# A change to a kernel

A Trainium2 kernel in raw Bass. Each change is traced through the code before it is run; then its result is given, and at the end why.

## The inputs

From the reference program:

~~~python
D_MODEL = 1024
BATCH = 1
SEQ = 512
DEPTH = 1
MIX_WIDTH = D_MODEL
MOBA_HEADS = 4
MOBA_WIDTH = MIX_WIDTH // 4
MOBA_DH = MOBA_WIDTH // MOBA_HEADS
MOBA_BLOCK = 256
MOBA_TOPK = 3
MOBA_Q_CHUNK = 16
MLSTM_HEADS = 4
MLSTM_WIDTH = MIX_WIDTH // 2
MLSTM_DV = MLSTM_WIDTH // MLSTM_HEADS
MLSTM_DQK = MLSTM_DV // 2
MLSTM_CHUNK = 64
MLSTM_CONV = 4
NSA_HEADS = 4
NSA_WIDTH = MIX_WIDTH - MOBA_WIDTH - MLSTM_WIDTH
NSA_DH = NSA_WIDTH // NSA_HEADS
NSA_CMP_LEN = 32
NSA_CMP_STRIDE = 16
NSA_CMP_HIDDEN = 256
NSA_SEL_BLOCK = 64
NSA_TOPN = 8
NSA_WINDOW = 512
NSA_Q_CHUNK = 64
D_FF = 4 * D_MODEL
NORM_EPS = 1e-6
NEG_INF = -1e30
IN_SPLITS = (
    MOBA_WIDTH, MOBA_WIDTH, MOBA_WIDTH,
    MLSTM_HEADS * MLSTM_DQK, MLSTM_HEADS * MLSTM_DQK,
    MLSTM_WIDTH, MLSTM_WIDTH,
    MLSTM_HEADS, MLSTM_HEADS,
    NSA_WIDTH,
    NSA_DH, NSA_DH, NSA_DH, NSA_DH, NSA_DH, NSA_DH,
    3 * NSA_HEADS,
)
D_IN = sum(IN_SPLITS)
kernel_name = 'hybrid_moba_mlstm_nsa_trunk'
def setup_inputs(seed: int = 0) -> dict:
    key = jax.random.key(seed)
    ks = jax.random.split(key, 14)
    f32 = jnp.float32
    def normal(k, shape, scale):
        return jax.random.normal(k, shape, f32) * scale
    qk_width = 2 * MLSTM_HEADS * MLSTM_DQK
    i_bias = normal(ks[5], (DEPTH, MLSTM_HEADS), 0.1)
    f_bias = jnp.linspace(3.0, 6.0, MLSTM_HEADS, dtype=f32)[None, :] + normal(ks[6], (DEPTH, MLSTM_HEADS), 0.1)
    return {
        'x': normal(ks[0], (BATCH, SEQ, D_MODEL), 1.0),
        'norm_g': 1.0 + normal(ks[1], (DEPTH, 4, D_MODEL), 0.02),
        'w_in': normal(ks[2], (DEPTH, D_MODEL, D_IN), D_MODEL ** -0.5),
        'mlstm_conv_w': normal(ks[3], (DEPTH, MLSTM_CONV, qk_width), MLSTM_CONV ** -0.5),
        'mlstm_conv_b': normal(ks[4], (DEPTH, qk_width), 0.02),
        'mlstm_gate_b': jnp.stack([i_bias, f_bias], axis=1),
        'nsa_cmp_pe': normal(ks[7], (DEPTH, 2, NSA_CMP_LEN, NSA_DH), 0.02),
        'nsa_cmp_w1': normal(ks[8], (DEPTH, 2, NSA_CMP_LEN * NSA_DH, NSA_CMP_HIDDEN), (NSA_CMP_LEN * NSA_DH) ** -0.5),
        'nsa_cmp_w2': normal(ks[9], (DEPTH, 2, NSA_CMP_HIDDEN, NSA_DH), NSA_CMP_HIDDEN ** -0.5),
        'head_g': 1.0 + normal(ks[10], (DEPTH, MIX_WIDTH), 0.02),
        'w_out': normal(ks[11], (DEPTH, MIX_WIDTH, D_MODEL), MIX_WIDTH ** -0.5),
        'w_mlp1': normal(ks[12], (DEPTH, D_MODEL, D_FF), D_MODEL ** -0.5),
        'w_mlp2': normal(ks[13], (DEPTH, D_FF, D_MODEL), D_FF ** -0.5),
    }
def setup_inputs(seed=0):
    import zlib
    import numpy as np
    out = dict(_drawn_inputs(seed))
    spreads = {}
    factors = {'mlstm_conv_b': 7.032, 'nsa_cmp_pe': 5.116, 'head_g': 3.844}
    for name, (base, spread) in spreads.items():
        noise = np.random.default_rng([zlib.crc32(name.encode()), seed]).standard_normal(out[name].shape)
        drawn = base * np.exp(spread * noise) if base else spread * noise
        out[name] = jnp.asarray(drawn.astype(out[name].dtype))
    for name, factor in factors.items():
        out[name] = (out[name] * factor).astype(out[name].dtype)
    return out
~~~

## The kernel

This version passes the check below. Parts that the changes do not touch are left out, as marked.

~~~python
from contextlib import ExitStack
import concourse.bass as bass
from concourse import mybir
ALU = mybir.AluOpType
ACT = mybir.ActivationFunctionType
AX = mybir.AxisListType
F32 = mybir.dt.float32
F32R = mybir.dt.float32r
BF16 = mybir.dt.bfloat16
I32 = mybir.dt.int32
P = 128
SEQ = 512
D = 1024
NT = SEQ // P
# ... lines 15 to 17 left out
HEADS = 4
FF = 4 * D
EPS = 1e-6
NEG = -1e30
CMP_STRIDE, CMP_LEN, CMP_HID = 16, 32, 256
NCMP = (SEQ - CMP_LEN) // CMP_STRIDE + 1
NP_ = NCMP + 1
MQ, MK, MV, LQ, LK, LV, LO, LI, LF, NQ, KC, VC, KSL, VSL, KWN, VWN, NG, DIN = (
    0, 256, 512, 768, 1024, 1280, 1792, 2304, 2308, 2312, 2568, 2632, 2696, 2760, 2824, 2888, 2952, 2964)
BV, BS, BW, BG, BI, BF, BN = 0, 256, 320, 384, 396, 400, 404
CHUNK = 2048
RAW = 2
# ... lines 30 to 44 stand in the diff
CHUNK_ORDER = [*range(C_MQ), C_CMP + 2, C_CMP + 3, *range(C_MQ, C_CMP + 2), *range(C_WO, C_MLP)]
CMP_BANK = [7, 0]
N_NSA = 4
NU = NT * len(PAIRS)
ML_UNITS = [(p, i) for p in range(2) for i in range(NT)]
ML_BANK = [2, 0]
S_BANK = [2, 3, 0, 1, 7]
O_BANK = [6, 6, 6, 6, 6, 7]
WO_BANK = [0, 6, 2, 4]
YT_BANK = [1, 2, 3, 2, 4, 5, 3, 2]
CT_S, CO_S = 1, (3, 6)
# ... lines 56 to 63 left out
TH, LAST = SEQ // 2, NB - 1
# ... lines 65 to 80 left out
SLOT = {s: n for n, s in enumerate(SLOTS)}
SLOT0 = C_MLP - (C_WO - C_CMP)
# ... lines 83 to 86 left out
def ring_slot(c):
    return c % 3 if c < C_CMP else [1, 2, 0, 3][(c - C_WO) % 4]
def ring_previous(c):
    if C_WO <= c < C_WO + 3:
        return [C_MQ, C_MK, C_NQ][c - C_WO]
    return c - 3 if c < C_CMP else c - 4
def raw_slot(c):
    return {C_CMP + 2: 2, C_CMP + 3: 3}.get(c, c % RAW)
def split_no(c):
    return c if c < C_CMP else c - (C_WO - C_CMP)
def build(nc, x, norm_g, w_in, conv_w, conv_b, gate_b, cmp_pe, cmp_w1, cmp_w2, head_g, w_out, w1, w2, out):
    ctx = ExitStack()
    with ctx:
        base = (nc.sbuf_base + 63) // 64 * 64
        cursor = [base]
        def at(name, shape, dt, offset):
            return nc.alloc_sbuf_tensor_at(name, shape, dt, offset=offset)
        def put(name, shape, dt):
            size = 2 if dt == BF16 else 4
            for d in shape[1:]:
                size *= d
            size = (size + 63) // 64 * 64
            cursor[0] += size
            return at(name, shape, dt, cursor[0] - size)
        raw = [put(f"raw{r}", [P, CHUNK], F32) for r in range(RAW)]
        ring_h = [put(f"ring_h{r}", [P, CHUNK], F32R) for r in range(3)]
        ring_l = [put(f"ring_l{r}", [P, CHUNK], F32R) for r in range(3)]
        o_xt = cursor[0]
        xT_h = put("xT_h", [P, NC, SEQ], F32R)
        xT_l = put("xT_l", [P, NC, SEQ], F32R)
        W = at("W", [P, 2, NT, NT + 1, P], F32, o_xt)
        pT = at("pT", [P, 2, NT, NT + 1, P], F32, o_xt)
        nq_st = at("nq_st", [P, HEADS, SEQ], F32R, o_xt + 20480)
        nk_st = at("nk_st", [P, 2, SEQ], F32R, o_xt + 28672)
        xres = put("xres", [P, NT, D], F32)
        gain_a = put("gain_a", [P, D], F32)
        ident = put("ident", [P, P], F32)
        zero1 = put("zero1", [P, 1], F32)
        eps1 = put("eps1", [P, 1], F32)
        stat = put("stat", [P, 256], F32)
        o_dead = cursor[0]
        identb = put("identb", [P, P], BF16)
        mask_s = put("mask_s", [P, P], BF16)
        mask_c = put("mask_c", [P, NT, 2, NP_], BF16)
        vis = put("vis", [P, NT], F32)
# ... lines 132 to 151 left out
        sel = at("sel", [HEADS, HEADS, P], F32R, o_cg)
        o_a = cursor[0]
        lv1 = at("lv1", [P, NT, HEADS, DV + 1], F32, o_a)
        qkT = at("qkT", [P, 4, SEQ], F32, o_a + 8320)
        ring_h.append(at("ring_h3", [P, CHUNK], F32R, o_a))
        ring_l.append(at("ring_l3", [P, CHUNK], F32R, o_a + 8320))
        y = at("y", [P, NT, D], F32, o_a + 16512)
        o_m = o_a + 32896
        mqT = at("mqT", [P, 2, SEQ], F32, o_m)
        mkT = at("mkT", [P, 2, SEQ], F32, o_m + 4096)
        nqT = at("nqT", [P, 2, SEQ], F32, o_m + 8192)
        gain_b = at("gain_b", [P, D], F32, o_m + 8192)
        mq_lo, mk_lo = at("mq_lo", [P, 2, SEQ], F32R, o_m), at("mk_lo", [P, 2, SEQ], F32R, o_m + 4096)
        nk_lo = at("nk_lo", [P, 2, SEQ], F32R, o_m + 12288)
        kselT = at("kselT", [P, SEQ], F32, o_m + 12288)
        kwinT = at("kwinT", [P, SEQ], F32, o_m + 14336)
        zB = at("zB", [P, NT, BN], F32, o_m + 16384)
        hid = at("hid", [P, NT, HEADS, DV + 1], F32, o_m + 22848)
        mq_st = at("mq_st", [P, HEADS, SEQ], F32R, o_m + 22848)
        o_p = o_m + 31104
        probs = at("probs", [P, 3, SEQ], F32, o_p)
        probsT = at("probsT", [P, 3, SEQ], F32, o_p + 6144)
        sig = at("sig", [P, 2, SEQ], F32, o_p)
        oT = at("oT", [P, SEQ], F32, o_p + 6144)
# ... lines 176 to 182 left out
        raw += [at("raw2", [P, CHUNK], F32, o_p), at("raw3", [P, CHUNK], F32, o_m + 22848)]
        work = at("work", [P, SEQ], F32, o_p + 8192)
        ysq = at("ysq", [P, SEQ], F32, o_p + 10240)
        junk = at("junk", [P, D], F32, o_p + 8192)
        o_r = o_p + 12288
        g_row = at("g_row", [HEADS, 3, SEQ], F32, o_r)
        m_split = at("m_split", [HEADS, 2, SEQ], F32R, o_r)
        nq_lo = at("nq_lo", [P, 2, SEQ], F32R, o_r)
        mk_st = [at("mk_st0", [P, 2, SEQ], F32R, o_m + 8192), at("mk_st1", [P, 2, SEQ], F32R, o_r)]
        mk_odd = [at("mk_odd0", [P, SEQ], F32R, o_cg), at("mk_odd1", [P, SEQ], F32R, o_r + 4096)]
# ... lines 193 to 203 left out
        last_h = at("last_h", [P, FB, SEQ], F32R, o_xt)
        last_l = at("last_l", [P, FB, SEQ], F32R, o_xt + 16384)
        yg = at("yg", [P, NT, D // 2], F32, o_a - 8192)
        gained = at("gained", [P, 2, SEQ], F32, o_m + 45056)
# ... lines 208 to 210 left out
        ps = ctx.enter_context(nc.psum_tensor("ps", [P, 8, 512], F32))
        SS_X, SS_ML, SS_NSA, SS_MB, SS_O, SS_X1, SS_Y = 0, 4, 20, 36, 52, 56, 60
        R_X, R_ML, R_NSA, R_MB, R_O, R_X1, R_Y = 68, 72, 88, 104, 120, 124, 128
        NMAX, RSUM, WK, ROOT = 132, 180, 228, 244
        BASE = 4
        def half_rows(m):
            return slice(DH * m, DH * m + DH)
        def mk_low(p, m):
            return mk_odd[p][:] if m else mk_lo[:, p]
        def rsum(u, m):
            return RSUM + 2 * u + m
        def block_of(grid_, odd, i, j):
            if odd:
                return grid_[:, i, j, :]
            up = slice(i.start + 1, i.stop + 1) if isinstance(i, slice) else i + 1
            return grid_[:, j, up, :]
        def sem(name):
            return ctx.enter_context(nc.semaphore(name))
        x_in = [sem(f"x_in{t}") for t in range(NT)]
        small_in = sem("small_in")
        gain0_in, g_cols_t, g_cols_ready, ones_set = sem("gain0_in"), sem("g_cols_t"), sem("g_cols_ready"), sem("ones_set")
        first_t, first_used, xf_ready = sem("first_t"), sem("first_used"), sem("xf_ready")
        diag_ready, row_done, xn_ready, x_scaled = sem("diag_ready"), sem("row_done"), sem("xn_ready"), sem("x_scaled")
        x1_half, row1_done, x_row_ready = sem("x1_half"), sem("row1_done"), sem("x_row_ready")
        x1_gained, held_set = sem("x1_gained"), sem("held_set")
        lv_half = [sem("lv_half0"), sem("lv_half1")]
        hi_first, x_rstd = sem("hi_first"), sem("x_rstd")
        gain1_in, gain2_in, gain3_in = sem("gain1_in"), sem("gain2_in"), sem("gain3_in")
        raw_in = [sem(f"raw_in{r}") for r in range(RAW + 2)]
        nq_hi, nq_lo_ready, nk_hi, nk_lo_ready = (sem(n) for n in ("nq_hi", "nq_lo_ready", "nk_hi", "nk_lo_ready"))
# ... lines 241 to 243 left out
        dup_in = sem("dup_in")
# ... lines 245 to 254 left out
        job_done = sem("job_done")
        read_v, read_a = sem("read_v"), sem("read_a")
# ... lines 257 to 269 left out
        ml_s, ml_p, ml_o, ml_used, ml_ss = sem("ml_s"), sem("ml_p"), sem("ml_o"), sem("ml_used"), sem("ml_ss")
# ... lines 271 to 286 left out
        def reads(n):
            return (read_v if READER[n] == "v" else read_a), READER[:n + 1].count(READER[n])
        def released(c):
            inside = [C_LV, C_B, C_LO, C_WO, C_WO + 1]
            if c in inside:
                return part_used, inside.index(c) + 1
            if c < C_WO:
                return job_done, {C_B + 1: J_B + 4, C_LQ: J_CONV + 2, C_LK: J_CONV + 4, C_LO + 1: J_LO + 4,
                                  C_KVS: J_KS + 1, C_NQ: J_NQ + 2, C_LV + 1: J_LV + 4, C_MQ: J_MQ + 2,
                                  C_MK: J_MK + 2}[c]
            return wo_done, {C_WO + 2: 7, C_WO + 3: 8}[c]
        def slot_free(n):
            if n < 8:
                return released(C_WO + n // 2)
# ... lines 301 to 330 left out
        def chunk_parts(c):
# ... lines 332 to 343 left out
            if c < C_CMP:
                return 256, [((0, 256), kn({C_LQ: LQ, C_LK: LK, C_NQ: NQ, C_MQ: MQ, C_MK: MK}[c], 256))]
            if c < C_WO:
# ... lines 347 to 349 left out
            kset, half = divmod(c - C_WO, 2)
# ... lines 351 to 362 left out
        def _(sp):
            def load_chunk(c):
# ... lines 365 to 368 left out
                elif C_WO <= c < C_WO + RAW:
                    sp.wait_ge(cmp_used, c - C_WO + 1)
                elif c >= RAW:
                    sp.wait_ge(lo_done, split_no(c - RAW) + 1)
                    if c - RAW in SHARED and raw_slot(c) < RAW:
                        sp.wait_ge(lo_first, SHARED.index(c - RAW) + 1)
                    if c == 2:
                        sp.wait_ge(first_used, 1)
                    if c == 3:
                        sp.wait_ge(job_done, J_LV + 1)
# ... lines 379 to 381 left out
                for j, ((n0, n), src) in enumerate(parts):
                    if C_CMP <= c < C_WO:
                        dst = view[DH * j:DH * j + DH, :, :]
                    elif C_WO <= c:
# ... lines 386 to 391 left out
            def load_lv(q, half):
                view, src = grid(raw[q], C_LV + q), chunk_parts(C_LV + q)[1][0][1]
                k = slice(2 * half, 2 * half + 2)
# ... lines 395 to 415 left out
            for c in CHUNK_ORDER[3:]:
                if c == C_WO:
                    sp.wait_ge(hn_ready, NT - 2)
                    sp.dma_start(gain_a[:], norm_g[0, 1:2, :].to_broadcast([P, D])).then_inc(gain1_in, 16)
                if c == C_WO + 2:
# ... lines 421 to 473 left out
            for t in range(NT - 1):
                for k, half in enumerate((1, 0)):
# ... lines 476 to 487 left out
        def _(pool):
            nc.gpsimd.memset(ident[:], 0.0).then_inc(consts, 1)
            pool.wait_ge(consts, 1)
            nc.gpsimd.affine_select(out=ident[:], in_=ident[:], compare_op=ALU.not_equal, fill=1.0, base=0,
# ... lines 492 to 496 left out
            nc.gpsimd.memset(sel[:].bitcast(F32), 0.0).then_inc(consts, 1)
            nc.gpsimd.memset(zero1[:], 0.0).then_inc(consts, 1)
            pool.wait_ge(consts, 8)
            nc.gpsimd.affine_select(out=identb[:], in_=identb[:], compare_op=ALU.not_equal, fill=1.0, base=0,
                                    pattern=[[-1, P]], channel_multiplier=1).then_inc(consts, 1)
            nc.gpsimd.affine_select(out=mask_s[:], in_=mask_s[:], compare_op=ALU.is_ge, fill=NEG, base=0,
                                    pattern=[[-1, P]], channel_multiplier=1).then_inc(consts, 1)
            nc.gpsimd.affine_select(out=mask_c[:], in_=mask_c[:], compare_op=ALU.is_ge, fill=NEG,
                                    base=1 - CMP_LEN, pattern=[[P, NT], [0, 2], [-CMP_STRIDE, NP_]],
                                    channel_multiplier=1).then_inc(consts, 1)
            nc.gpsimd.affine_select(out=vis[:], in_=vis[:], compare_op=ALU.is_ge, fill=0.0,
                                    base=1 - CMP_LEN, pattern=[[P, NT]],
                                    channel_multiplier=1).then_inc(consts, 1)
            nc.gpsimd.affine_select(out=sel[:], in_=sel[:].bitcast(F32), compare_op=ALU.not_equal, fill=1.0, base=0,
                                    pattern=[[-1, HEADS], [0, P]], channel_multiplier=1).then_inc(consts, 1)
            def low_half(c):
# ... lines 513 to 515 left out
                step = SEQ if c >= C_WO else n - n0
                for a in range(n0, n, step):
                    last = nc.gpsimd.tensor_tensor(ring_l[r][:, a:a + step], raw[c % RAW][:, a:a + step],
                                                   ring_h[r][:, a:a + step].bitcast(F32), ALU.subtract)
                last.then_inc(lo_done, 1)
            for c in (C_LV, C_LV + 1):
                for half in range(2):
# ... lines 523 to 525 left out
                        pool.wait_ge(hi_first, split_no(c) + 1)
                    n = slice(1024 * half, 1024 * half + 1024)
                    last = nc.gpsimd.tensor_tensor(ring_l[c][:, n], raw[c][:, n], ring_h[c][:, n].bitcast(F32), ALU.subtract)
                last.then_inc(lo_done, 1)
            for c in range(2, C_CMP):
                low_half(c)
            def nq_low(h):
                r = half_rows(h % 2)
                pool.wait_ge(nq_hi, h + 1)
                nc.gpsimd.tensor_tensor(nq_lo[r, h // 2, :], nqT[r, h // 2, :], nq_st[r, h, :].bitcast(F32),
                                        ALU.subtract).then_inc(nq_lo_ready, 1)
                pool.wait_ge(nq_lo_ready, h + 1)
            for h in range(HEADS):
                if h == 2:
                    pool.wait_ge(job_done, J_MB + HEADS)
                    pool.wait_ge(w_ready, 2)
                    nq_low(0)
                    nq_low(1)
                pool.wait_ge(w_exp, h + 1)
                for i in range(NT):
                    last = nc.gpsimd.affine_select(out=block_of(W[:, h // 2], h % 2, i, i), in_=block_of(W[:, h // 2], h % 2, i, i), compare_op=ALU.is_ge,
                                                   fill=0.0, base=0, pattern=[[1, P]], channel_multiplier=-1)
                last.then_inc(w_ready, 1)
            pool.wait_ge(w_ready, HEADS)
            nq_low(2)
            nq_low(3)
            low_half(C_WO)
            low_half(C_WO + 1)
            def moba_low(n):
                kind, h = MB_ORDER[n]
                p, m = divmod(h, 2)
                r = half_rows(m)
                if kind == "k":
                    pool.wait_ge(mk_hi, h + 1)
                    if h == 1:
# ... lines 561 to 570 left out
            pool.wait_ge(lo_done, split_no(C_WO) + 2)
# ... lines 572 to 586 left out
            low_half(C_WO + 2)
            low_half(C_WO + 3)
# ... lines 589 to 599 left out
                                        ALU.subtract).then_inc(lo_done, 1)
            pool.wait_ge(gain3_in, 16)
            for t in range(NT):
                pool.wait_ge(acc_ready, PER_STRASSEN * LAST + 2 * t + 1)
                if t < NT - 1:
                    nc.gpsimd.tensor_tensor(yg[:, t, :], y[:, t, 0:512], gain_a[:, 0:512], ALU.mult).then_inc(yg_ready, 1)
                else:
                    nc.gpsimd.tensor_tensor(yg[:, t, 0:own], y[:, t, 0:own], gain_a[:, 0:own], ALU.mult).then_inc(own_gained, 1)
            pool.wait_ge(own_scaled, 1)
            nc.gpsimd.tensor_tensor(xres[:, NT - 1, 0:own], yg[:, NT - 1, 0:own], xres[:, NT - 1, 0:own], ALU.add).then_inc(pool_res, 1)
        @block.scalar
        def _(act):
            def high_half(c):
                act.wait_ge(raw_in[c % RAW], raw_full(c))
                if c == C_WO + 3:
                    act.wait_ge(ml_o, len(ML_UNITS))
                elif c >= 3:
                    act.wait_ge(*released(ring_previous(c)))
                n, r = size(c), ring_slot(c)
                nc.scalar.activation(ring_h[r][:, 0:n], raw[c % RAW][:, 0:n], ACT.Copy).then_inc(hi_done, 1)
            act.wait_ge(eps_set, 1)
            nc.scalar.activation(stat[:, ROOT + 8:ROOT + 9], eps1[:], ACT.Sqrt)
            def root(ss, r, beside=eps1[:]):
                nc.scalar.activation(stat[:, r:r + 1], stat[:, ss:ss + 1], ACT.Sqrt, scale=1.0 / D,
                                     bias=beside).then_inc(root_done, 1)
            def x_root(t):
                act.wait_ge(x_in[t], 16)
                nc.scalar.activation(junk[:], xres[:, t, :], ACT.Square,
# ... lines 628 to 630 left out
            def lv_high(q, half):
                act.wait_ge(raw_in[q] if half else lv_half[q], 16)
                n = slice(1024 * half, 1024 * half + 1024)
                nc.scalar.activation(ring_h[q][:, n], raw[q][:, n], ACT.Copy).then_inc(hi_done if half else hi_first, 1)
            def x_scale(t):
                act.wait_ge(x_rstd, t + 1)
                nc.scalar.activation(y[:, t, :], xres[:, t, :], ACT.Copy, scale=stat[:, R_X + t:R_X + t + 1]).then_inc(hn_ready, 1)
            def x_diag(t):
                act.wait_ge(x_rstd, t + 1)
                nc.scalar.activation(rstd_diag[:, t, :], ident[:], ACT.Copy, scale=stat[:, R_X + t:R_X + t + 1]).then_inc(diag_ready, 1)
            def x_high(t):
                for b in range(2):
# ... lines 643 to 646 left out
                    nc.scalar.activation(xT_h[:, 4 * b:4 * b + 4, t * P:(t + 1) * P],
                                         ps[:, X_BANK[t] + b, :].rearrange("p (c q) -> p c q", c=4),
                                         ACT.Copy).then_inc(xh_ready, 1)
# ... lines 650 to 670 left out
            def conv_linear(n):
                act.wait_ge(job_done, J_CONV + n + 1)
                if n == 0:
                    act.wait_ge(params_ready, 1)
                nc.scalar.activation(qkT[:, n, :], ps[:, (J_CONV + n) % 8, :], ACT.Identity,
# ... lines 676 to 686 left out
            act.wait_ge(*reads(J_B + NT - 1))
            nc.scalar.activation(gt[:], zB[:, :, BG:BG + 12], ACT.Sigmoid).then_inc(gates_ready, 1)
            high_half(8)
            for t in range(NT):
                act.wait_ge(job_done, J_LO + t + 1)
                nc.scalar.activation(y[:, t, 256:768], ps[:, (J_LO + t) % 8, :], ACT.Sigmoid).then_inc(read_a, 1)
            high_half(9)
            act.wait_ge(job_done, J_LF + 1)
            nc.scalar.activation(g_row[:, 0, :], ps[0:HEADS, J_LF % 8, :], ACT.Abs, bias=gb[:, 1:2]).then_inc(lf_step, 1)
# ... lines 696 to 699 left out
            act.wait_ge(job_done, J_KV + 1)
            act.wait_ge(params_ready, 2)
            nc.scalar.activation(blk[:, :, NCMP], peT[:], ACT.Copy).then_inc(blk_ready, 1)
            for a in range(2):
                src = ps[:, J_KV % 8, :].rearrange("p (n b) -> p b n", b=16)[:, :, a:a + NCMP]
                last = nc.scalar.activation(blk[:, 16 * a:16 * a + 16, 0:NCMP], src, ACT.Copy)
                last.then_inc(read_a if a else blk_ready, 1)
            act.wait_ge(job_done, J_KS + 1)
            nc.scalar.activation(kselT[0:DH, :], ps[0:DH, J_KS % 8, :], ACT.Copy).then_inc(ks_ready, 1)
            nc.scalar.activation(kwinT[DH:P, :], ps[DH:P, J_KS % 8, :], ACT.Copy).then_inc(read_a, 1)
            act.wait_ge(ks_ready, 1)
            act.dma_start(kselT[DH:P, :], kselT[0:DH, :]).then_inc(dup_in, 16)
            act.wait_ge(read_a, reads(J_KS)[1])
            act.dma_start(kwinT[0:DH, :], kwinT[DH:P, :]).then_inc(dup_in, 16)
            high_half(10)
            for p in range(2):
                act.wait_ge(job_done, J_NQ + p + 1)
                nc.scalar.activation(nqT[:, p, :], ps[:, (J_NQ + p) % 8, :], ACT.Copy, scale=DH ** -0.5).then_inc(read_a, 1)
            act.wait_ge(job_done, J_GC + 1)
            nc.scalar.activation(gcol[:].rearrange("p t h -> p (t h)"), ps[:, J_GC % 8, 0:16], ACT.Copy).then_inc(gcol_ready, 1)
            nc.scalar.activation(emc[:].rearrange("p t h -> p (t h)"), ps[:, J_GC % 8, 16:32], ACT.Exp,
                                 scale=-1.0).then_inc(read_a, 1)
            high_half(11)
# ... lines 723 to 732 stand in the diff
            act.wait_ge(gcol_ready, 1)
            for h in range(HEADS):
                if h == 2:
                    act.wait_ge(read_a, reads(J_NQ + 1)[1])
                    nq_high(0)
                    nq_high(1)
                act.wait_ge(job_done, J_MB + h + 1)
                for j in range(NT):
                    last = nc.scalar.activation(block_of(W[:, h // 2], h % 2, slice(j, NT), j),
                                                ps[:, (J_MB + h) % 8, j * P:SEQ].rearrange("p (i t) -> p i t", t=P),
                                                ACT.Exp, scale=-1.0, bias=gcol[:, j, h:h + 1])
# ... lines 744 to 749 stand in the diff
                p, i = ML_UNITS[u]
                act.wait_ge(ml_o, u + 1)
                nc.scalar.activation(hid[:, i, 2 * p:2 * p + 2, :],
                                     ps[:, 7 - u % 2, :].rearrange("p (m d) -> p m d", m=2)[:, :, 0:DV + 1],
                                     ACT.Copy).then_inc(ml_used, 1)
            def ml_squares(u):
                p, i = ML_UNITS[u]
                act.wait_ge(ml_used, u + 1)
                for m in range(2):
                    h = 2 * p + m
# ... lines 760 to 764 left out
            def moba_high(n):
# ... lines 766 to 768 left out
                if kind == "k":
                    if h == 0:
                        act.wait_ge(cs_done, 1)
                        act.wait_ge(read_v, reads(J_MK + 1)[1])
                    if h == 2:
                        act.wait_ge(co_done, 2)
                    nc.scalar.activation(mk_st[p][r, m, :], mkT[r, p, :], ACT.Copy).then_inc(mk_hi, 1)
                else:
                    if h == 0:
                        act.wait_ge(ml_y, 2)
                        act.wait_ge(read_a, reads(J_MQ + 1)[1])
                    nc.scalar.activation(mq_st[r, h, :], mqT[r, p, :], ACT.Copy).then_inc(mq_hi, 1)
            for u in range(len(ML_UNITS)):
# ... lines 782 to 786 left out
                if u == 3:
                    act.wait_ge(kv_cmp, 1)
                    nc.scalar.activation(kcT[:], ps[:, 4, 0:NP_], ACT.Copy).then_inc(kc_ready, 1)
                if u in (3, 4):
                    high_half(C_WO + u - 3)
# ... lines 792 to 806 left out
            def copy_t(u):
# ... lines 808 to 811 left out
                nc.scalar.activation(block_of(pT[:, g % 2], 1, i, slice(0, i + 1)),
                                     ps[:, 5, 0:(i + 1) * P].rearrange("p (j q) -> p j q", q=P), ACT.Copy).then_inc(pt_a, 1)
            def copy_o(g):
# ... lines 815 to 817 left out
                nc.scalar.activation(oT[:], ps[:, O_BANK[g], :], ACT.Copy).then_inc(ot_ready, 1)
            def squares(g):
                br, p = PAIRS[g]
                if br == "sel":
# ... lines 822 to 828 left out
            def y_high(k):
                c = K_ORDER[k]
                act.wait_ge(yt_done, k + 1)
                nc.scalar.activation(xT_h[:, c, :], ps[:, YT_BANK[k], :], ACT.Copy,
# ... lines 833 to 837 left out
            for u in range(NU):
# ... lines 839 to 846 left out
                if u == 0:
                    act.wait_ge(ct_done, 1)
                    nc.scalar.activation(cexpT[:].rearrange("p t q -> p (t q)"), ps[:, 6, :], ACT.Copy).then_inc(ct_ready, 1)
                if g >= 2 and i == 0:
                    squares(g - 2)
                if u in (15, 19):
                    high_half(C_WO + 2 + (u == 19))
# ... lines 854 to 864 left out
            def hm_high(t):
                for b in range(2):
                    act.wait_ge(hmt_done, 2 * t + b + 1)
                    nc.scalar.activation(xT_h[:, 4 * b:4 * b + 4, t * P:(t + 1) * P],
                                         ps[:, WO_BANK[t] + b, :].rearrange("p (c q) -> p c q", c=4),
                                         ACT.Copy).then_inc(hmh_ready, 1)
            def slot_high(n):
                act.wait_ge(*slot_loaded(n))
                act.wait_ge(*slot_free(n))
                nc.scalar.activation(slot(ring_h, n), slot_source(n), ACT.Copy).then_inc(hi_done, 1)
# ... lines 875 to 904 left out
            def relu_squared(f):
# ... lines 906 to 909 left out
                if f % 2 == 0 and f < FB * LAST:
                    act.wait_ge(s_ready, f // 2)
                    nc.scalar.activation(a21[:], tile[:, 0:TH], ACT.Square)
                    tile = tile[:, TH:SEQ]
                nc.scalar.activation(tile, tile, ACT.Square).then_inc(sq_ready, 1)
            def a_high(q):
# ... lines 916 to 918 left out
                nc.scalar.activation(a_h[:, q % 2, 0:3], squares_of(q)[:, 1:4, :], ACT.Copy).then_inc(ah_ready, 1)
            def a_sum_high(q):
                nc.scalar.activation(a_h[:, q % 2, 3:7], a_sum[q % 2][:], ACT.Copy).then_inc(sh_ready, 1)
# ... lines 922 to 979 left out
            for f in range(FB):
                nc.scalar.activation(last_h[:, f, :], ps[:, up_bank(FB * LAST + f), :], ACT.Copy).then_inc(ah_ready, 1)
            for j in range(4):
                down_high(LAST, j)
            for t in range(NT):
                if t == 2:
                    act.wait_ge(gain3_in, 16)
                    act.wait_ge(acc_ready, PER_STRASSEN * LAST + 4)
                    for (n0, n1), bank in zip(((own, wide_end), (wide_end, D)), LAST_BANK[1]):
                        nc.scalar.activation(ps[:, bank, 0:n1 - n0], gain_a[:, n0:n1], ACT.Copy).then_inc(held_set, 1)
# ... lines 990 to 1003 left out
            nc.scalar.activation(yg[:, NT - 1, 0:own], yg[:, NT - 1, 0:own], ACT.Copy,
# ... lines 1005 to 1008 left out
        def _(dve):
# ... lines 1010 to 1089 left out
            for t in range(NT):
                dve.wait_ge(job_done, J_LV + t + 1)
                held = ps[:, (J_LV + t) % 8, :].rearrange("p (h d) -> p h d", h=HEADS)
# ... lines 1093 to 1096 left out
            for t in range(NT):
                dve.wait_ge(job_done, J_B + t + 1)
                nc.vector.tensor_copy(zB[:, t, :], ps[:, (J_B + t) % 8, 0:BN]).then_inc(read_v, 1)
# ... lines 1100 to 1106 left out
            for n in range(4):
                dve.wait_ge(conv_lin, n + 1)
                for back in (1, 2, 3):
                    ins = nc.vector.scalar_tensor_tensor(
                        qkT[:, n, back:SEQ], ps[:, (J_CONV + n) % 8, 0:SEQ - back],
                        cols[:, 4 * (3 - back) + n:4 * (3 - back) + n + 1], qkT[:, n, back:SEQ], ALU.mult, ALU.add)
# ... lines 1113 to 1116 left out
                dve.wait_ge(read_v, reads(J_CONV + n)[1])
# ... lines 1118 to 1122 left out
            link(nc.vector.tensor_scalar(g_row[:, 1, :], ps[0:HEADS, J_LF % 8, :], gb[:, 1:2], 0.0, ALU.add, ALU.min))
            link(nc.vector.tensor_tensor(g_row[:, 1, :], g_row[:, 1, :], g_row[:, 0, :], ALU.subtract))
            link(nc.vector.tensor_tensor_scan(g_row[:, 0, :], g_row[:, 1, :], zero1[0:HEADS, :].to_broadcast([HEADS, SEQ]),
                                              0.0, ALU.add, ALU.add))
            dve.wait_ge(job_done, J_LI + 1)
            nc.vector.scalar_tensor_tensor(g_row[:, 1, :], ps[0:HEADS, J_LI % 8, :], gb[:, 0:1], g_row[:, 0, :],
                                           ALU.add, ALU.subtract).then_inc(read_v, 1)
            dve.wait_ge(read_v, reads(J_LI)[1])
# ... lines 1131 to 1135 left out
            dve.wait_ge(job_done, J_GC + 1)
            nc.vector.tensor_copy(m_split[:, 0, :], g_row[:, 2, :]).then_inc(m_ready, 1)
            dve.wait_ge(m_ready, 1)
            nc.vector.tensor_tensor(m_split[:, 1, :], g_row[:, 2, :], m_split[:, 0, :].bitcast(F32), ALU.subtract).then_inc(m_ready, 1)
            for p in range(2):
                dve.wait_ge(job_done, J_MK + p + 1)
                nc.vector.tensor_copy(mkT[:, p, :], ps[:, (J_MK + p) % 8, :]).then_inc(read_v, 1)
            for k, keys_ in enumerate((kselT, kwinT)):
                dve.wait_ge(nk_hi, k + 1)
                nc.vector.tensor_tensor(nk_lo[:, k, :], keys_[:], nk_st[:, k, :].bitcast(F32), ALU.subtract).then_inc(nk_lo_ready, 1)
            dve.wait_ge(job_done, J_H + 1)
# ... lines 1147 to 1149 left out
            dve.wait_ge(job_done, J_H + 2)
            nc.vector.tensor_copy(cg[:, 0], ps[:, HT_BANK, 0:4 * NP_].rearrange("p (t n) -> p t n", t=2)).then_inc(read_v, 1)
            def gelu():
                dve.wait_ge(read_v, READER.count("v"))
# ... lines 1154 to 1214 left out
                dve.wait_ge(s_done, s + 1)
                nc.vector.tensor_reduce(stat[:, NMAX + s:NMAX + s + 1], ps[:, S_BANK[s % 5], 0:w], AX.X, ALU.max,
                                        negate=True).then_inc(mx_done, 1)
            for u, (p, i) in enumerate(ML_UNITS):
                w = (i + 1) * P
                for m in range(2):
                    s, h = 2 * u + m, 2 * p + m
                    dve.wait_ge(ml_s, u + 1)
                    dve.wait_ge(w_ready, h + 1)
                    if s >= 3:
                        dve.wait_ge(ml_o, (s - 3) // 2 + 1)
                    nc.vector.tensor_tensor(probsT[:, s % 3, 0:w].rearrange("p (j t) -> p j t", t=P),
                                            ps[:, ML_BANK[u % 2] + m, 0:w].rearrange("p (j t) -> p j t", t=P),
                                            block_of(W[:, h // 2], h % 2, i, slice(0, i + 1)), ALU.mult).then_inc(ml_p, 1)
                if u == 2:
                    gelu_rest()
                if u == 1:
                    gelu()
                if u == 3:
                    cmp_values()
                if u == 5:
                    cmp_max()
            row_max(0)
            row_max(1)
            cmp_probs()
            row_max(2)
            def cmp_gated(half):
# ... lines 1242 to 1250 left out
            def copy_t(u):
# ... lines 1252 to 1255 left out
                nc.vector.tensor_copy(block_of(pT[:, g % 2], 0, i, slice(0, i + 1)),
                                      ps[:, 4, 0:(i + 1) * P].rearrange("p (j q) -> p j q", q=P)).then_inc(pt_v, 1)
            def coefficients(g):
# ... lines 1259 to 1264 left out
                if br != "moba":
                    gates = gt[:].rearrange("p i (h b) -> p i h b", b=3)[:, :, 2 * p:2 * p + 2, 1 if br == "sel" else 2]
# ... lines 1267 to 1282 left out
            def head_sums(g):
                br, p = PAIRS[g]
                if br == "sel":
# ... lines 1286 to 1347 left out
            def base(ss, n):
# ... lines 1349 to 1351 left out
            for t in range(NT):
# ... lines 1353 to 1357 left out
                for half in range(2):
                    dve.wait_ge(o_sq, 2 * t + half + 1)
                    if half == 0:
                        base(SS_Y + 2 * t, 2 * t)
                    h = slice(512 * half, 512 * half + 512)
# ... lines 1363 to 1366 left out
                for half in range(2):
                    h = slice(512 * half, 512 * half + 512)
# ... lines 1369 to 1375 left out
                base(SS_O + 2 * t, 2 * t + 1)
# ... lines 1377 to 1380 left out
                for half in range(2):
                    h = slice(512 * half, 512 * half + 512)
# ... lines 1383 to 1387 left out
            def finish(t):
                dve.wait_ge(y_sq, 2 * t + 1)
                base(SS_Y + 2 * t, t)
# ... lines 1391 to 1518 left out
            base(SS_Y + 2 * t, t)
# ... lines 1520 to 1526 left out
            for k, (n0, n1, held) in enumerate(parts):
# ... lines 1528 to 1531 left out
        def _(pe):
# ... lines 1533 to 1536 left out
            def bank_free(n):
                if n >= 8:
                    pe.wait_ge(*reads(n - 8))
# ... lines 1540 to 1556 left out
            def first_group():
# ... lines 1558 to 1569 left out
                for q in range(2):
                    pe.wait_ge(xf_ready, q + 1)
                    w = grid(raw[q], C_LV + q)
                    for k in range(4):
# ... lines 1574 to 1581 left out
                        last = nc.tensor.matmul(ps[:, J_LV % 8, :], xf[:, 4 * q + k, :], w[:, k, :], start=(q == 0 and k == 0),
                                                stop=(q == 1 and k == 3))
                    last.then_inc(job_done if q else first_used, 1)
# ... lines 1585 to 1591 left out
                for t in range(1, NT):
                    for q in range(2):
                        pe.wait_ge(xl_ready, 2 * X_ORDER.index(t) + q + 1)
                        wh, wl = chunk(C_LV + q)
                        for k in range(4):
# ... lines 1597 to 1599 left out
                            last = mm3(ps[:, (J_LV + t) % 8, :], xT_h[:, kk, t * P:(t + 1) * P], xT_l[:, kk, t * P:(t + 1) * P],
                                       wh[:, k, :], wl[:, k, :], kk == 0, kk == NC - 1)
                        if q == 1:
                            last.then_inc(job_done, 1)
# ... lines 1604 to 1612 left out
            def token_group(j0, c0, n):
                for q in range(2):
                    wh, wl = chunk(c0 + q)
                    for t in range(NT):
                        if q == 0:
                            bank_free(j0 + t)
# ... lines 1619 to 1622 left out
                        if q == 1:
                            last.then_inc(job_done, 1)
                        elif t == NT - 1:
                            last.then_inc(part_used, 1)
            def feature_group(j0, c):
                wh, wl = chunk(c)
                for j in range(2):
                    bank_free(j0 + j)
                    if j0 + j == J_CONV + PARAM_BANK:
                        pe.wait_ge(params_ready, 2)
                    for k in range(NC):
                        last = mm3(ps[:, (j0 + j) % 8, :], wh[:, k, j * P:(j + 1) * P], wl[:, k, j * P:(j + 1) * P],
                                   xT_h[:, k, :], xT_l[:, k, :], k == 0, k == NC - 1)
                    last.then_inc(job_done, 1)
            first_group()
            pe.wait_ge(xl_ready, 2 * NT)
            token_group(J_B, C_B, BN)
            pe.wait_ge(consts, 13)
            pe.wait_ge(small_in, 16 * 8)
            pe.wait_ge(*reads(J_LV + PARAM_BANK))
            nc.tensor.transpose(ps[:, PARAM_BANK, 0:28], rows[:], ident[0:28, 0:28])
            nc.tensor.transpose(ps[:, PARAM_BANK, 64:96], pe_rows[:], ident[0:32, 0:32]).then_inc(params_t, 1)
            feature_group(J_CONV, C_LQ)
            feature_group(J_CONV + 2, C_LK)
            token_group(J_LO, C_LO, 512)
            pe.wait_ge(*reads(J_B + NT - 1))
            for job, b0 in ((J_LI, BI), (J_LF, BF)):
                bank_free(job)
                for t in range(NT):
                    last = nc.tensor.transpose(ps[0:HEADS, job % 8, t * P:(t + 1) * P], zB[:, t, b0:b0 + HEADS], ident[:])
                last.then_inc(job_done, 1)
            feature_group(J_KV, C_KVS)
            feature_group(J_NQ, C_NQ)
            bank_free(J_GC)
            pe.wait_ge(read_v, reads(J_LF)[1])
            for k, r in enumerate((1, 0)):
                for t in range(NT):
                    c = 16 * k + HEADS * t
# ... lines 1661 to 1673 stand in the diff
            pe.wait_ge(*reads(J_KV))
            for q in range(4):
                c = C_CMP + q
                pe.wait_ge(raw_in[raw_slot(c)], raw_full(c))
                w = grid(raw[raw_slot(c)], c)
                for k in range(8):
                    l = 8 * q + k
                    g = l % 4
                    for j in range(2):
                        r = half_rows(j)
                        last = nc.tensor.matmul(ps[NP_ * g:NP_ * g + NP_, CMP_BANK[j], 0:CMP_HID], blk[r, l, :], w[r, k, :],
                                                start=(l < 4), stop=(l >= CMP_LEN - 4), skip_group_check=True)
                last.then_inc(job_done if q == 3 else cmp_used, 1)
            def ml_scores(u):
                p, i = ML_UNITS[u]
                if u >= 2:
                    pe.wait_ge(ml_p, 2 * u - 2)
                for j in range(i + 1):
                    for m in range(2):
                        r = slice(DH * m, DH * m + DH)
                        last = nc.tensor.matmul(ps[:, ML_BANK[u % 2] + m, j * P:(j + 1) * P], qkT[r, 2 + p, j * P:(j + 1) * P],
                                                qkT[r, p, i * P:(i + 1) * P], start=True, stop=True)
                last.then_inc(ml_s, 1)
            def ml_values(u):
                p, i = ML_UNITS[u]
                pe.wait_ge(ml_p, 2 * u + 2)
                if u == 1:
                    pe.wait_ge(*reads(J_MB + HEADS - 1))
                if u >= 2:
                    pe.wait_ge(ml_used, u - 1)
                for m in range(2):
                    for j in range(i + 1):
                        last = nc.tensor.matmul(ps[:, 7 - u % 2, 256 * m:256 * m + DV + 1],
                                                probsT[:, (2 * u + m) % 3, j * P:(j + 1) * P],
                                                lv1[:, j, 2 * p + m, :], start=(j == 0), stop=(j == i))
                last.then_inc(ml_o, 1)
            def score(s):
                u, m = divmod(s, 2)
                g, i = divmod(u, NT)
                br, p = PAIRS[g]
                if s >= 5:
# ... lines 1715 to 1721 left out
                    pe.wait_ge(mq_in[p], 32)
                bank = S_BANK[s % 5]
                if br == "moba":
                    q, kh, kl = mq_st[:, 2 * p + m], mk_st[p][:, m], mk_low(p, m)
                else:
                    b = ("sel", "win").index(br)
                    q, kh, kl = nq_st[:, 2 * p + m], nk_st[:, b], nk_lo[:, b]
                nc.tensor.matmul(ps[:, bank, 0:n], q[:, i * P:(i + 1) * P], kh[:, 0:n], start=True, stop=False)
                nc.tensor.matmul(ps[:, bank, 0:n], q[:, i * P:(i + 1) * P], kl[:, 0:n], start=False, stop=True)
                nc.tensor.matmul(ps[:, bank, w - P:w], identb[:], mask_s[:], start=False,
                                 stop=True, skip_group_check=True).then_inc(s_done, 1)
            pe.wait_ge(silu_done, 4)
            pe.wait_ge(*reads(J_MK + 1))
            pe.wait_ge(*reads(J_MB))
            ml_scores(0)
            pe.wait_ge(*reads(J_MB + 1))
            pe.wait_ge(read_v, reads(J_H)[1])
            pe.wait_ge(fold_ready, 1)
            for t in range(2):
                for j in range(2):
                    n0 = NP_ * (2 * t + j)
                    last = nc.tensor.matmul(ps[:, HT_BANK, n0:n0 + NP_], hsb[:, j, t * P:(t + 1) * P], fold[:],
                                            start=True, stop=True)
            last.then_inc(job_done, 1)
            for u in range(len(ML_UNITS)):
                if u + 1 < len(ML_UNITS):
                    ml_scores(u + 1)
                if u == 3:
                    pe.wait_ge(gelu_ready, 1)
                    for t in range(2):
# ... lines 1752 to 1759 left out
                if u == 4:
# ... lines 1761 to 1765 left out
                    for i in range(NT):
                        for p in range(2):
                            for m in range(2):
                                r = slice(DH * m, DH * m + DH)
# ... lines 1770 to 1773 left out
                if u == 6:
                    pe.wait_ge(nk_lo_ready, 2)
                    pe.wait_ge(nq_in, 16 * HEADS)
                    pe.wait_ge(ml_p, 14)
# ... lines 1778 to 1804 left out
            def values(g):
# ... lines 1806 to 1812 left out
                for j in range(NT):
                    for m in range(2):
                        v0 = {"sel": BS, "win": BW, "moba": BV + DH * (2 * p + m)}[br]
                        last = nc.tensor.matmul(ps[DH * m:DH * m + DH, O_BANK[g], j * P:SEQ], zB[:, j, v0:v0 + DH],
                                                block_of(pT[:, g % 2], m, slice(j, NT), j), start=(j == 0), stop=True,
# ... lines 1818 to 1850 left out
            def project(t, half, k_lo, k_hi):
                for k in range(k_lo, k_hi):
                    kset, kk = divmod(k, 4)
                    wh, wl = grid(ring_h[ring_slot(C_WO + 2 * kset + half)], C_WO), grid(ring_l[ring_slot(C_WO + 2 * kset + half)], C_WO)
# ... lines 1855 to 1879 left out
            pe.wait_ge(lo_done, split_no(C_WO) + 4)
# ... lines 1881 to 1913 left out
            def up(f):
                if f >= 8:
                    pe.wait_ge(acc_ready, PER_STRASSEN) if f < 10 else pe.wait_ge(al_ready, f // 2 - 1)
                up_part(f, EARLY_T * P if f < EARLY_F else 0, SEQ).then_inc(up_done, 1)
# ... lines 1918 to 1936 left out
            def down_last():
                slots = [mlp_slot(SLOT["down", LAST, j]) for j in range(4)]
                pe.wait_ge(al_ready, 2 * LAST + FB)
                for t in range(NT):
# ... lines 1941 to 1943 left out
                    for n0, n1 in pieces:
# ... lines 1945 to 1949 left out
                        n = slice(n0 - 512 * e, n1 - 512 * e)
# ... lines 1951 to 1974 left out
def kernel(**inputs):
# ... lines 1976 to 1984 left out
    o = nc.dram_tensor("out_0", (1, SEQ, D), F32, kind="ExternalOutput").ap()
# ... lines 1986 to 1988 left out
~~~

## The check

Each version is built for the chip and then run in the instruction-level simulator with its race detector on. The run must end, and the outputs must be finite and agree with the reference within bounds. A version can fail by a data race, a semaphore race, a deadlock, NaN or inf, wrong values, a read of memory that it has not written, or a refusal by the build. The simulator fills memory that was never written with NaN and refuses most reads of bytes that still belong to an earlier tile.

## Change 1, to the kernel above

~~~diff
--- before.py
+++ after.py
@@ -30,15 +30,15 @@
 C_LV, C_B, C_LQ, C_LK, C_LO, C_KVS, C_NQ, C_MQ, C_MK, C_CMP, C_WO, C_MLP = 0, 2, 4, 5, 6, 8, 9, 10, 11, 12, 16, 20
 FB = 4
 NB = FF // P // FB
-J_LV, J_B, J_CONV, J_LO, J_LI, J_LF, J_KV, J_KS, J_NQ, J_GC, J_MQ, J_MK, J_MB, J_H = (
-    0, 4, 8, 12, 16, 17, 18, 19, 20, 22, 23, 25, 27, 31)
+J_LV, J_B, J_CONV, J_LO, J_LI, J_LF, J_KV, J_KS, J_NQ, J_GC, J_MQ, J_MB, J_MK, J_H = (
+    0, 4, 8, 12, 16, 17, 18, 19, 20, 22, 23, 25, 29, 31)
 NJOB = 33
 HT_BANK = 4
 PARAM_BANK = 3
 X_BANK = [4, 2, 6, 6]
 X_ORDER = [1, 2, 3, 0]
 ROW_BANK = 3
-READER = "vvvv" "vvvv" "vvvv" "aaaa" "v" "v" "a" "a" "aa" "a" "aa" "vv" "aaaa" "vv"
+READER = "vvvv" "vvvv" "vvvv" "aaaa" "v" "v" "a" "a" "aa" "a" "aa" "aaaa" "vv" "vv"
 K_ORDER = [2, 3, 4, 5, 6, 7, 0, 1]
 PAIRS = [("sel", 0), ("sel", 1), ("win", 0), ("win", 1), ("moba", 0), ("moba", 1)]
 SHARED = ()
@@ -723,10 +723,6 @@
             for p in range(2):
                 act.wait_ge(job_done, J_MQ + p + 1)
                 nc.scalar.activation(mqT[:, p, :], ps[:, (J_MQ + p) % 8, :], ACT.Copy, scale=DH ** -0.5).then_inc(read_a, 1)
-            act.wait_ge(job_done, J_MK + 2)
-            act.wait_ge(dup_in, 32)
-            for k, keys_ in enumerate((kselT, kwinT)):
-                nc.scalar.activation(nk_st[:, k, :], keys_[:], ACT.Copy).then_inc(nk_hi, 1)
             def nq_high(h):
                 r = half_rows(h % 2)
                 nc.scalar.activation(nq_st[r, h, :], nqT[r, h // 2, :], ACT.Copy).then_inc(nq_hi, 1)
@@ -744,6 +740,10 @@
                 last.then_inc(read_a, 1)
                 act.wait_ge(read_a, reads(J_MB + h)[1])
                 nc.scalar.activation(zero1[:], zero1[:], ACT.Copy).then_inc(w_exp, 1)
+            act.wait_ge(job_done, J_MK + 2)
+            act.wait_ge(dup_in, 32)
+            for k, keys_ in enumerate((kselT, kwinT)):
+                nc.scalar.activation(nk_st[:, k, :], keys_[:], ACT.Copy).then_inc(nk_hi, 1)
             nq_high(2)
             nq_high(3)
             def ml_evict(u):
@@ -1661,13 +1661,13 @@
                     last = nc.tensor.transpose(ps[:, J_GC % 8, c:c + HEADS], g_row[:, r, t * P:(t + 1) * P], ident[0:HEADS, 0:HEADS])
             last.then_inc(job_done, 1)
             feature_group(J_MQ, C_MQ)
-            feature_group(J_MK, C_MK)
             for h in range(HEADS):
                 bank_free(J_MB + h)
                 if h == 0:
                     pe.wait_ge(m_ready, 2)
                 nc.tensor.matmul(ps[:, (J_MB + h) % 8, :], sel[:, h, :], m_split[:, 0, :], start=True, stop=False)
                 nc.tensor.matmul(ps[:, (J_MB + h) % 8, :], sel[:, h, :], m_split[:, 1, :], start=False, stop=True).then_inc(job_done, 1)
+            feature_group(J_MK, C_MK)
             pe.wait_ge(*reads(J_MQ))
             pe.wait_ge(*reads(J_MQ + 1))
             pe.wait_ge(blk_ready, 2)
~~~

### Trace

1. The hunks.
   - Constants: J_MB moves from 27..30 to 25..28 and J_MK from 25..26 to 29..30. READER entries 25..30 go from "vvaaaa" to "aaaavv". PSUM banks of these jobs are job % 8.
   - Scalar, removed block: the waits on job_done J_MK+2 and dup_in 32, and the two nk_st writes with nk_hi.
   - Scalar, added block: the same lines after the W loop, before nq_high(2).
   - Tensor: feature_group(J_MK, C_MK) now follows the four sel × m_split matmul pairs.

2. Job numbers. New banks: MB 25,26,27,28 → 1,2,3,4; MK 29,30 → 5,6; H 31 → 7 and 0 (`CMP_BANK`), 32 → 4 (`HT_BANK`). PE increments job_done in the order MQ (24, 25), MB (26..29), MK (30, 31). The ACT wait `job_done, J_MB + h + 1` is 26..29, the DVE wait `J_MK + p + 1` is 30, 31, and J_H+1 is 32. These agree with PE order. No job number is skipped.

3. Reader counts. ACT increments read_a for MQ, then MB 25..28, as READER lists them. DVE increments read_v for LI and LF, then MK 29, 30, then H. The moved nk_st block increments nk_hi only. `bank_free(25..30)` waits for jobs 17..22, all read by code that does not need MB or MK. The counts hold.

4. Does the new order deadlock? The MB matmuls wait m_ready 2, which DVE sets after job_done J_GC+1 = 23 and before mkT. MK needs chunk 11, whose high half is ACT's `high_half(11)` before the W loop, and whose low half comes in Pool's loop before the W selects. At h == 2 Pool waits job_done J_MB + HEADS = 29, and PE reaches this without Pool. ACT's nk_st block waits for 31, also reached by PE alone. No cycle appears.

5. What does the moved feature group read? `feature_group` issues mm3 with `xT_h[:, k, :], xT_l[:, k, :]` for k = 0..7. xT_h is 8·512·4 = 16384 bytes at o_xt, and xT_l is the next 16384. W is `at("W", [P, 2, NT, NT + 1, P], F32, o_xt)`: 2·4·5·128·4 = 20480 bytes at the same offset. It covers all of xT_h and the first 4096 bytes of xT_l.

6. Who orders the W writes after those reads? For h = 0 ACT waits gcol_ready 1 and job_done 26, then writes `block_of(W[:, 0], 0, slice(0, 4), 0)`, which is W[:, 0, 0, 1:5, :]: bytes 512..2559 of xT_h, covering chunk 0 from column 128 on and part of chunk 1. Before the change job_done J_MB+1 was 28, incremented after both MK groups, so that wait covered the last reader of xT_h. Now 26 is reached by the first MB matmul, and both MK groups (30, 31) still have to read xT_h. The removed wait on J_MK+2 also stood before the loop; now it stands behind it. Between them ACT waits only on read_a values and, at h ≥ 1, on job_done 27..29. None includes MK. Nothing orders the writes with the reads, so exponentials can replace the activations.

7. The same region, other writers. At h == 2 `nq_high(0)` writes nq_st at o_xt+20480, inside xT_l, gated by a read_a count and nq's own job. Pool's affine_select on W waits w_exp, and from h == 2 it also stands behind job_done 29; neither covers MK. These can also meet MK's reads. The nk_st writes at o_xt+28672 do wait for job_done 31, so that one is ordered.

8. PSUM reuse. `ml_scores(0)` writes banks 2 and 3 after reads(J_MK + 1) and reads(J_MB). Formerly those jobs held banks 2 and 3. Now MB+1 and MB+2 hold them, and reads(J_MB) covers bank 1 only. ACT may still be reading J_MB+1 or J_MB+2 when PE writes columns 0..127. DVE's MK reads do not follow ACT's exponentials. This is a second unordered pair; the PSUM page of the Trainium skill says a same-bank, same-quadrant access by two engines is a collision that hardware does not arbitrate.

9. HT_BANK 4 now holds MB+3, while PE waits reads(J_MB+1). Is that open too? PE also waits reads(J_H), which DVE raises after its nk_lo pair, which waits nk_hi 1 and 2, which ACT raises after waiting for read_a of MB+3. So bank 4 is closed. In ml_values(1), bank 6 held MK+1, and reads(J_MK+1) has been waited for.

10. Weighing. The overlap of W with xT_h is open on the normal schedule: the exponentials follow the first MB job directly while PE has two long MK groups ahead. The detector should report that pair before any value is compared; the bank 2 and 3 pair comes later. Wrong mkT values would be the consequence. The forecast is a data race.

Verdict before the run: it fails with a data race (chance of passing: 2 in 100).

### Result

The version failed with a data race.

~~~text
RaceCondition: Single-core race (core 0)
WRITE(W_59) without proper synchronization with prior op READ(xT_h_57) which is PE instruction #578, but this WRITE is only synchronized with PE instructions through #571.
Prior Instruction I-3827 :  PE Matmult wait:S[read_a]>=8 out=[dt.float32@ps_set+2560:[[4096, 128], [1, 512]]] in=[dt.float32r@xT_h_57_set:[[4096, 128], [1, 512]], dt.float32r@ring_h2_53_set:[[2048, 128], [1, 128]]] start_tensor_calc=True stop_tensor_calc=False tile_size=(128, 128) tile_position=(0, 0) 
Current Instruction I-771 : ACT Activation wait:S[job_done]>=26 out=[dt.float32@W_59_set+128:[[5120, 128], [1, 512]]] in=[dt.float32@ps_set+512:[[4096, 128], [1, 512]], dt.float32@gcol_84_set:[[16, 128], [1, 1]], -1, 0] func=ActivationFunctionType.Exp 
~~~

## Why change 1 failed

Another version passed the same check. Against the failing version (the hunks that bear on the fault; 3 others are left out):

~~~diff
--- before.py
+++ after.py
@@ -30,15 +30,16 @@
 C_LV, C_B, C_LQ, C_LK, C_LO, C_KVS, C_NQ, C_MQ, C_MK, C_CMP, C_WO, C_MLP = 0, 2, 4, 5, 6, 8, 9, 10, 11, 12, 16, 20
 FB = 4
 NB = FF // P // FB
-J_LV, J_B, J_CONV, J_LO, J_LI, J_LF, J_KV, J_KS, J_NQ, J_GC, J_MQ, J_MB, J_MK, J_H = (
-    0, 4, 8, 12, 16, 17, 18, 19, 20, 22, 23, 25, 29, 31)
+J_LV, J_B, J_CONV, J_LO, J_LI, J_LF, J_KV, J_KS, J_NQ, J_GC, J_MQ, J_MK, J_H = (
+    0, 4, 8, 12, 16, 17, 18, 19, 20, 22, 23, 27, 31)
+J_MB = (25, 26, 29, 30)
 NJOB = 33
 HT_BANK = 4
 PARAM_BANK = 3
 X_BANK = [4, 2, 6, 6]
 X_ORDER = [1, 2, 3, 0]
 ROW_BANK = 3
-READER = "vvvv" "vvvv" "vvvv" "aaaa" "v" "v" "a" "a" "aa" "a" "aa" "aaaa" "vv" "vv"
+READER = "vvvv" "vvvv" "vvvv" "aaaa" "v" "v" "a" "a" "aa" "a" "aa" "aa" "vv" "aa" "vv"
 K_ORDER = [2, 3, 4, 5, 6, 7, 0, 1]
 PAIRS = [("sel", 0), ("sel", 1), ("win", 0), ("win", 1), ("moba", 0), ("moba", 1)]
 SHARED = ()
@@ -114,7 +115,9 @@
         o_xt = cursor[0]
         xT_h = put("xT_h", [P, NC, SEQ], F32R)
         xT_l = put("xT_l", [P, NC, SEQ], F32R)
-        W = at("W", [P, 2, NT, NT + 1, P], F32, o_xt)
+        W = at("W", [P, NT, NT + 1, P], F32, o_xt + 10240)
+        W_own = [at("W_own0", [P, NT, NT, P], F32, base + 4 * CHUNK * RAW),
+                 at("W_own1", [P, NT, NT, P], F32, base + 4 * CHUNK * (RAW + 3))]
         pT = at("pT", [P, 2, NT, NT + 1, P], F32, o_xt)
         nq_st = at("nq_st", [P, HEADS, SEQ], F32R, o_xt + 20480)
         nk_st = at("nk_st", [P, 2, SEQ], F32R, o_xt + 28672)
@@ -224,6 +227,8 @@
                 return grid_[:, i, j, :]
             up = slice(i.start + 1, i.stop + 1) if isinstance(i, slice) else i + 1
             return grid_[:, j, up, :]
+        def decay(h, i, j):
+            return W_own[h][:, i, j, :] if h < 2 else block_of(W, h % 2, i, j)
         def sem(name):
             return ctx.enter_context(nc.semaphore(name))
         x_in = [sem(f"x_in{t}") for t in range(NT)]
@@ -611,6 +616,8 @@
         def _(act):
             def high_half(c):
                 act.wait_ge(raw_in[c % RAW], raw_full(c))
+                if c == C_WO + 2:
+                    act.wait_ge(ml_p, 2 * NT)
                 if c == C_WO + 3:
                     act.wait_ge(ml_o, len(ML_UNITS))
                 elif c >= 3:
@@ -729,21 +736,21 @@
             act.wait_ge(gcol_ready, 1)
             for h in range(HEADS):
                 if h == 2:
+                    act.wait_ge(job_done, J_MK + 2)
+                    act.wait_ge(dup_in, 32)
+                    for k, keys_ in enumerate((kselT, kwinT)):
+                        nc.scalar.activation(nk_st[:, k, :], keys_[:], ACT.Copy).then_inc(nk_hi, 1)
                     act.wait_ge(read_a, reads(J_NQ + 1)[1])
                     nq_high(0)
                     nq_high(1)
-                act.wait_ge(job_done, J_MB + h + 1)
+                act.wait_ge(job_done, J_MB[h] + 1)
                 for j in range(NT):
-                    last = nc.scalar.activation(block_of(W[:, h // 2], h % 2, slice(j, NT), j),
-                                                ps[:, (J_MB + h) % 8, j * P:SEQ].rearrange("p (i t) -> p i t", t=P),
+                    last = nc.scalar.activation(decay(h, slice(j, NT), j),
+                                                ps[:, J_MB[h] % 8, j * P:SEQ].rearrange("p (i t) -> p i t", t=P),
                                                 ACT.Exp, scale=-1.0, bias=gcol[:, j, h:h + 1])
                 last.then_inc(read_a, 1)
-                act.wait_ge(read_a, reads(J_MB + h)[1])
+                act.wait_ge(read_a, reads(J_MB[h])[1])
                 nc.scalar.activation(zero1[:], zero1[:], ACT.Copy).then_inc(w_exp, 1)
-            act.wait_ge(job_done, J_MK + 2)
-            act.wait_ge(dup_in, 32)
-            for k, keys_ in enumerate((kselT, kwinT)):
-                nc.scalar.activation(nk_st[:, k, :], keys_[:], ACT.Copy).then_inc(nk_hi, 1)
             nq_high(2)
             nq_high(3)
             def ml_evict(u):
@@ -1660,14 +1667,18 @@
                     c = 16 * k + HEADS * t
                     last = nc.tensor.transpose(ps[:, J_GC % 8, c:c + HEADS], g_row[:, r, t * P:(t + 1) * P], ident[0:HEADS, 0:HEADS])
             last.then_inc(job_done, 1)
-            feature_group(J_MQ, C_MQ)
-            for h in range(HEADS):
-                bank_free(J_MB + h)
+            def spread(h):
+                bank_free(J_MB[h])
                 if h == 0:
                     pe.wait_ge(m_ready, 2)
-                nc.tensor.matmul(ps[:, (J_MB + h) % 8, :], sel[:, h, :], m_split[:, 0, :], start=True, stop=False)
-                nc.tensor.matmul(ps[:, (J_MB + h) % 8, :], sel[:, h, :], m_split[:, 1, :], start=False, stop=True).then_inc(job_done, 1)
+                nc.tensor.matmul(ps[:, J_MB[h] % 8, :], sel[:, h, :], m_split[:, 0, :], start=True, stop=False)
+                nc.tensor.matmul(ps[:, J_MB[h] % 8, :], sel[:, h, :], m_split[:, 1, :], start=False, stop=True).then_inc(job_done, 1)
+            feature_group(J_MQ, C_MQ)
+            spread(0)
+            spread(1)
             feature_group(J_MK, C_MK)
+            spread(2)
+            spread(3)
             pe.wait_ge(*reads(J_MQ))
             pe.wait_ge(*reads(J_MQ + 1))
             pe.wait_ge(blk_ready, 2)
@@ -1732,9 +1743,8 @@
                                  stop=True, skip_group_check=True).then_inc(s_done, 1)
             pe.wait_ge(silu_done, 4)
             pe.wait_ge(*reads(J_MK + 1))
-            pe.wait_ge(*reads(J_MB))
+            pe.wait_ge(*reads(J_MB[1]))
             ml_scores(0)
-            pe.wait_ge(*reads(J_MB + 1))
             pe.wait_ge(read_v, reads(J_H)[1])
             pe.wait_ge(fold_ready, 1)
             for t in range(2):
~~~

`W` and `xT_h` both start at `o_xt`. For h = 0, ACT waits for `J_MB + h + 1` = 26, then writes `W[:, 0, 0, 1:5, :]`, bytes 512 to 2559 (the message's `W_59_set+128`, 512 elements).

In the failing order, PE raises job_done to 26 with the first `sel` matmul pair and runs `feature_group(J_MK, C_MK)` only after all four. The message's PE read waits for read_a 8, which is `bank_free(29)`, and writes bank 5, the first MK job. ACT is ordered only through PE #571; the read is #578.

In the original kernel job_done J_MB+1 was 28, raised after both MK jobs, and the wait for `J_MK + 2` also stood before the loop.

The repair cures this. Heads 0 and 1 go to `W_own`, 8192 bytes each in ring slot 0 high and low, last used by chunk 9. Heads 2 and 3 stay over xT, behind `act.wait_ge(job_done, J_MK + 2)` = 29. `act.wait_ge(ml_p, 2 * NT)` holds the refill of slot 0 until DVE has used heads 0 and 1.

The deciding rule, that engines are ordered only by semaphores, is in the skill's overview, which calls unsynchronised access a real hazard. A chip could therefore feed exponentials into MK's matmuls (not run).

The trace in hindsight. The forecast was right. Step 6 decided it, with step 5's overlap; its byte range and its value 26 match the message. 

The result settles step 6 only. Step 7's `nq_st` writes and step 8's banks 2 and 3 are not named by the message. On the printed lines both stand: MB+1 and MB+2 are jobs 26 and 27, while `reads(J_MB)` covers job 25. The passing version has neither. `nq_high(0)` follows the wait for 29. MB[1] holds bank 2 and the first MK job bank 3, and PE waits for `reads(J_MB[1])` and `reads(J_MK + 1)` before `ml_scores(0)`. Step 4's finding of no cycle rests partly on left-out load lines.

To carry over. When jobs on one engine are reordered, take each buffer placed over an input of the delayed job and check that the count its writer waits for still comes after that job. Recheck which PSUM bank each renumbered job holds against the waits before its reuse.
